# A change to a kernel

A Trainium2 kernel in raw Bass. Each change is traced through the code before it is run; then its result is given, and at the end why.

## The inputs

From the reference program:

~~~python
D_MODEL = 1024
BATCH = 1
SEQ = 256
DEPTH = 1
CHUNK = 64
CONV_CH = D_MODEL
CONV_K = 31
D_INNER = 2 * D_MODEL
HEAD_DIM = 64
N_HEADS = D_INNER // HEAD_DIM
N_GROUPS = 8
HEADS_PER_GROUP = N_HEADS // N_GROUPS
D_STATE = 128
SSM_CONV_K = 4
XBC_CH = D_INNER + 2 * N_GROUPS * D_STATE
FFN_HIDDEN = ((8 * D_MODEL // 3 + 255) // 256) * 256
RMS_EPS = 1e-6
LN_EPS = 1e-5
OFF_Z = 2 * CONV_CH
OFF_XBC = OFF_Z + D_INNER
OFF_DT = OFF_XBC + XBC_CH
OFF_GATE = OFF_DT + N_HEADS
IN_COLS = OFF_GATE + 2 * D_MODEL
LRU_HEADS = 16
LRU_HEAD_DIM = 64
D_LRU = LRU_HEADS * LRU_HEAD_DIM
SC_GROUPS = 8
SC_GROUP_DIM = 64
D_SC = SC_GROUPS * SC_GROUP_DIM
D_MIX = D_LRU + D_SC
D_IN = 2 * D_LRU + 3 * D_SC
LRU_CONV_WIDTH = 4
SC_CONV_WIDTH = 3
RG_C = 8.0
D_FF = 3 * D_MODEL
FFN_CONV_WIDTH = 3
EPS = 1e-6
_drawn_inputs = setup_inputs
def setup_inputs(seed=0):
    out = dict(first_inputs(seed))
    for name, value in second_inputs(seed + 1).items():
        if name != "x":
            out[name + "_2"] = value
    return out
def setup_inputs(seed=0):
    import zlib
    import numpy as np
    out = dict(_drawn_inputs(seed))
    spreads = {}
    factors = {'gate_b': 8.0,
     'glu_b': 4.783,
     'conv_ln_b': 5.726,
     'conv_pw_b': 3.452,
     'ssm_conv_b': 2.689,
     'norm1_g_2': 5.926,
     'lru_conv_b_2': 27.568,
     'lru_ba_2': 64.0,
     'lru_bx_2': 64.0,
     'norm2_g_2': 46.376,
     'final_g_2': 7.493}
    for name, (base, spread) in spreads.items():
        noise = np.random.default_rng([zlib.crc32(name.encode()), seed]).standard_normal(out[name].shape)
        drawn = base * np.exp(spread * noise) if base else spread * noise
        out[name] = jnp.asarray(drawn.astype(out[name].dtype))
    for name, factor in factors.items():
        out[name] = (out[name] * factor).astype(out[name].dtype)
    return out
~~~

## The kernel

This version passes the check below. Parts that the changes do not touch are left out, as marked.

~~~python
from contextlib import ExitStack
import numpy as np
import concourse.bass as bass
from concourse import mybir
F32 = mybir.dt.float32
F32R = mybir.dt.float32r
ALU = mybir.AluOpType
ACT = mybir.ActivationFunctionType
P = 128
T = 256
D = 1024
KD = D // P
TT = T // P
PIECE = 8 * P
RING = 8
LEAD = 6
UP_LEAD = 8
LRU_LEAD = 10
# ... lines 19 to 24 left out
HD = 64
# ... lines 26 to 28 left out
KF = FFN // P
# ... lines 30 to 52 left out
UP1 = MIX0 + KD
DOWN1 = UP1 + 2 * KF
LRUX0 = DOWN1 + KF
SC0 = LRUX0 + KD
# ... lines 57 to 68 left out
APART = (1, 2, 3, 4, 5)
PARAMS = [("mix_pre_g", KD), ("glu_b", 2 * KD), ("conv_dw_w", KD * CONV_K), ("conv_dw_b", KD),
          ("conv_ln_g", KD), ("conv_ln_b", KD), ("conv_pw_b", KD), ("ssm_conv_w", 32 * SSM_K),
          ("ssm_conv_b", 32), ("d_skip", 16), ("ssm_norm_g", 16), ("gate_b", 2 * KD), ("mix_post_g", KD),
          ("ffn_pre_g", KD), ("ffn_post_g", KD), ("norm1_g_2", KD), ("lru_conv_w_2", KD * LRU_K),
# ... lines 74 to 93 left out
        turn = dict(zip(IN_AT + OUT_AT, packed[0] + packed[1]))
# ... lines 95 to 104 left out
def split_order(p, turn=0):
# ... lines 106 to 109 left out
class Count:
    def __init__(self, sem):
        self.sem, self.n, self.turn = sem, 0, None
    def value(self):
        return self.n if self.turn is None else self.n + self.per * self.turn
    def up(self, instruction):
        instruction.then_inc(self.sem, 1)
        self.n += 1
        return self.value()
    def enter(self, turn, per):
        self.turn, self.per, self.start = turn, per, self.n
    def leave(self, turns):
        assert self.n - self.start == self.per, (self.n - self.start, self.per)
        self.n, self.turn = self.start + self.per * turns, None
def hybrid_kernel(nc, x_in, weights, params_in, w_dt, lru_w, consts, out):
    cs_dram = nc.dram_tensor("cs_dram", [HEADS + HPG, T], F32).ap()
    stack = ExitStack()
    with stack:
        def sb(name, shape, dt=F32, scope=stack):
            return scope.enter_context(nc.sbuf_tensor(name, shape, dt))
        def sem(name):
            return stack.enter_context(nc.semaphore(name))
# ... lines 132 to 136 left out
        h_lo, h_hi = h[:, :, 0:T], h[:, :, T:2 * T]
# ... lines 138 to 190 left out
        stage3 = sb("stage3", [P, 2, T], scope=s4)
        m_apart = sb("m_apart", [P, len(APART) - 2, 2 * T], F32R, s4)
# ... lines 193 to 200 left out
        sc_sum = sb("sc_sum", [P, T], scope=s5)
# ... lines 202 to 213 left out
        A = [stack.enter_context(nc.psum_tensor(f"A{i}", [P, 512], F32)) for i in range(4)]
        B = stack.enter_context(nc.psum_tensor("B", [P, 4, 512], F32))
        sums = A[3][:, 0:TT]
        rstd = A[3][:, T:2 * T]
        def acc_out(m):
            return B[:, m % 4, (m // 4) * T:(m // 4 + 1) * T]
        def down1_done(m):
            return DOWN1 + 2 * KD + (DOWN1_REST * m + DOWN1_REST - 1) // 8 + 1
# ... lines 222 to 236 left out
        up1_sums, up1_rstd = B[:, 3, 0:TT], B[:, 3, T:2 * T]
# ... lines 238 to 240 left out
        down_sums, down_rstd = B[:, 1, 0:TT], B[:, 1, T:2 * T]
# ... lines 242 to 244 left out
        mix_x = {k: hid[:, KD + k, :] for k in APART}
        mix_m = {k: hid[:, 2 * KD + k, :] for k in APART}
        down_x = {k: h[:, k, :] for k in APART}
        down_m = {k: m_apart[:, i - 2, :] if i > 1 else m_stage[:, :] if i else hid[:, KF, :] for i, k in enumerate(APART)}
        mix_apart, down_apart = B[:, 0, 0:T], B[:, 3, 0:T]
# ... lines 250 to 261 left out
        hi_ready, lo_ready, pieces_done = sem("hi_ready"), sem("lo_ready"), sem("pieces_done")
# ... lines 263 to 279 left out
        yt_ready, first_tap = sem("yt_ready"), sem("first_tap")
        conv_operand_ready, mixed_ready = sem("conv_operand_ready"), sem("mixed_ready")
        m_copied = sem("m_copied")
        conv_high, conv_low = sem("conv_high"), sem("conv_low")
        conv_sum_ready, centred, conv_norm, mix_drained = (
            sem("conv_sum_ready"), sem("centred"), sem("conv_norm"), sem("mix_drained"))
        x_new, lru_w_loaded, c_ready, sp_exp = sem("x_new"), sem("lru_w_loaded"), sem("c_ready"), sem("sp_exp")
        copied, xp_ready, bd_ready, bd_drained, a_ready, m2_ready, mult_ready, gelu_ready = (
            sem("copied"), sem("xp_ready"), sem("bd_ready"), sem("bd_drained"), sem("a_ready"), sem("m2_ready"),
            sem("mult_ready"), sem("gelu_ready"))
        sc_copied, tap_ready, conv2_ready = sem("sc_copied"), sem("tap_ready"), sem("conv2_ready")
        lru_tap, sc_ready, lru_ready = sem("lru_tap"), sem("sc_ready"), sem("lru_ready")
        sc_x_used = sem("sc_x_used")
        sc_high, sc_low, sc_free = sem("sc_high"), sem("sc_low"), sem("sc_free")
        out_ready, stored = sem("out_ready"), sem("stored")
        half_copied, up_half = sem("half_copied"), sem("up_half")
        output_done = sem("output_done")
        early_scaled = sem("early_scaled")
        weighted, pool_out = sem("weighted"), sem("pool_out")
# ... lines 299 to 305 stand in the diff
            return par[:, bass.ds(c + AT[name], 1)]
        block = stack.enter_context(nc.Block())
        @block.sync
        def _(sp_):
            def load_x(quarter):
                ks = slice(quarter * 2, quarter * 2 + 2)
                sp_.dma_start(x[:, ks, :], x_in[:, ks, :]).then_inc(x_loaded[quarter], 16)
            def load_first_piece(half_w, landed):
                at = slice(half_w * PIECE // 2, (half_w + 1) * PIECE // 2)
                sp_.dma_start(raw[:, 0, at], weights[0, :, 0, at]).then_inc(landed, 16)
            load_x(0)
            load_first_piece(0, first_half)
            load_x(1)
            load_x(2)
            load_first_piece(1, loaded[0])
            load_x(3)
            sp_.dma_start(cst[:, 0:2 * P], consts[:, 0:2 * P]).then_inc(const_loaded, 16)
            for p, src in enumerate(stream_order()):
                if p == 0:
# ... lines 325 to 376 left out
            for c in range(DVE_OUT, KD):
                pool.wait_ge(weighted, c + 1)
                nc.gpsimd.tensor_tensor(m_wide[:, c, :], m_wide[:, c, :], rs, ALU.mult).then_inc(pool_out, 1)
        @block.tensor
        def _(pe):
            mm = nc.tensor.matmul
            def tile(slot, j, hi, lo, dst, first, last, free=False):
                wh = w_hi[:, slot, j * P:(j + 1) * P]
                wl = w_lo[:, slot, j * P:(j + 1) * P]
                mm(dst, wh, lo, start=first, stop=False, skip_group_check=free)
                mm(dst, wh, hi, start=False, stop=False, skip_group_check=free)
                return mm(dst, wl, hi, start=False, stop=last, skip_group_check=free)
            def native_loaded(p, turn=0):
                pe.wait_ge(loaded[p % RING], 16 * (p // RING + 1) + 16 * turn)
            def native_piece(p, dst, operand, ready=None):
                native_loaded(p)
                for k in range(KD):
                    if ready is not None:
# ... lines 395 to 406 stand in the diff
                ins.then_inc(pieces_done, 1)
            def wide_piece(p, turn, bank):
                pe.wait_ge(lo_ready, split_order(p, turn))
                for k in range(KD):
                    mm(bank, w_hi[:, p % RING, k * P:(k + 1) * P], h[:, k, :], start=k == 0, stop=False,
                       skip_group_check=True)
                    ins = mm(bank[:, 0:T], w_lo[:, p % RING, k * P:(k + 1) * P], h_hi[:, k, :], start=False,
                             stop=k == KD - 1, skip_group_check=True)
                ins.then_inc(pieces_done, 1)
            def clear_accumulators():
                for b in range(4):
                    mm(B[:, b, 0:TT], zero[:, :], zero[:, 0:TT], start=True, stop=False, skip_group_check=True)
            def two_pieces(p, bank0, bank1, hi, lo, ready, n):
                pe.wait_ge(lo_ready, split_order(p + 1))
                for k in range(KD):
                    pe.wait_ge(ready, n + k + 1)
                    for j, bank in enumerate((bank0, bank1)):
                        ins = tile((p + j) % RING, k, hi[:, k, :], lo[:, k, :], bank, k == 0, k == KD - 1)
                        if k == KD - 1:
                            ins.then_inc(pieces_done, 1)
            def residual_sums(summed_n, squares_n, norm_bank):
                pe.wait_ge(squares_summed, summed_n)
                for t in range(TT):
                    mm(norm_bank[:, t:t + 1], sq_sum[:, 0, t * P:(t + 1) * P], ones[:, 0:1], start=t == 0, stop=False,
                       skip_group_check=True)
                pe.wait_ge(squares_ready, squares_n + KD)
                for t in range(TT):
                    ins = mm(norm_bank[:, t:t + 1], sq_wide[:, KD - 1, t * P:(t + 1) * P], ones[:, 0:1], start=False,
                             stop=True, skip_group_check=True)
                ins.then_inc(sums_ready, 1)
            def spread_residual(summed_n, norm_n, squares_n, bank, after=8, norm_bank=A[3]):
                residual_sums(summed_n, squares_n, norm_bank)
                stay_clocked(bank, 4)
                spread_scale(norm_n, norm_bank)
                stay_clocked(bank, after)
            def apart_residual(p, n, bank, evacuated, summed_n, norm_n, squares_n, norm_bank, xs, ms, apart):
                pe.wait_ge(lo_ready, split_order(p))
                pe.wait_ge(x_low, n * len(APART))
                pe.wait_ge(m_copied, evacuated)
                for i, k in enumerate(APART):
                    if i == 2:
                        residual_sums(summed_n, squares_n, norm_bank)
                    tile(p % RING, k, xs[k][:, T:], xs[k][:, 0:T], bank, i == 0, False, True)
                spread_scale(norm_n, norm_bank)
                pe.wait_ge(m_low, n * len(APART))
                for k in APART:
                    ins = tile(p % RING, k, ms[k][:, T:], ms[k][:, 0:T], apart, k == APART[0], k == APART[-1], True)
                ins.then_inc(m_products, 1)
            def scaled_four(p, operand, summed_n, norm_n, banks, norm_bank):
                pe.wait_ge(lo_ready, split_order(p + 3))
                for k in range(KD):
                    at = slice(k * P, (k + 1) * P)
                    pe.wait_ge(stage_hi, operand + k + 1)
                    for j in range(k in APART, 4):
                        mm(banks[j], w_hi[:, (p + j) % RING, at], h_hi[:, k, :], start=k == 0 and j > 0, stop=False,
                           skip_group_check=True)
                        mm(banks[j], w_lo[:, (p + j) % RING, at], h_hi[:, k, :], start=False, stop=False,
                           skip_group_check=True)
                    pe.wait_ge(operand_ready, operand + k + 1)
                    for j in range(k in APART, 4):
                        ins = mm(banks[j], w_hi[:, (p + j) % RING, at], h_lo[:, k, :], start=False, stop=k == KD - 1,
# ... lines 468 to 477 stand in the diff
                    ins = mm(bank[:, t:t + 1], sq_sum[:, 0, t * P:(t + 1) * P], ones[:, 0:1], start=True, stop=True)
                ins.then_inc(sums_ready, 1)
            def spread_scale(n, bank=A[3]):
                pe.wait_ge(scale_ready, n)
                for t in range(TT):
                    ins = nc.tensor.transpose(bank[:, T + t * P:T + (t + 1) * P], scale[:, t:t + 1].to_broadcast([P, P]), ident)
                ins.then_inc(rstd_ready, 1)
            def stay_clocked(bank, n):
                for _ in range(n):
                    mm(bank, zero[:, :], zero[:, :].unsqueeze(1).to_broadcast([P, 4, P]), start=True, stop=True,
                       skip_group_check=True)
            pe.wait_ge(constants_written, 4)
            stay_clocked(A[2][:, :], 12)
            gained_x = v[:, :, PAD:]
            pe.wait_ge(first_half, 16)
            for k in range(KD):
                if k == KD // 2:
                    native_loaded(GLU0)
# ... lines 496 to 499 left out
            for k in range(KD):
                if k == 3:
                    pe.wait_ge(const_loaded, 16)
                    summed_squares(1, B[:, 3, :])
                if k == 6:
                    spread_scale(1, B[:, 3, :])
# ... lines 506 to 513 left out
            for c in range(1, KD):
                for j in range(2):
                    if c >= 2:
                        pe.wait_ge(pairs_drained, c - 1)
                    p, dst = GLU0 + 2 * c + j, A[2 * (c % 2) + j][:, 0:T]
                    if p in NATIVE:
                        native_piece(p, dst, hf, staged if p == GLU0 + 2 else None)
                    else:
                        chunk_piece(p, 0, dst, h_hi, h_lo, 0 if p == GLU0 + 4 else None)
# ... lines 523 to 526 left out
            def step_transposes():
# ... lines 528 to 530 left out
                for n, src in enumerate([dtw[0:HEADS, 0, 0:P], dtw[0:HEADS, 0, P:T], dtw[0:HEADS, 1, 0:P],
# ... lines 532 to 536 left out
            def single(p, o, turn=0, g=0):
# ... lines 538 to 541 left out
                chunk_piece(p, turn, ring_bank(o), h_hi, h_lo)
# ... lines 543 to 577 left out
            def y_scale(g):
                spread_scale(g + 2)
            def out_piece(p, turn, g, c, between=None):
                native_loaded(p, turn)
                pe.wait_ge(scale_read, g + 2)
                for m in range(KD):
                    if between is not None and m == KD // 2:
# ... lines 585 to 616 left out
            summed_squares(2)
            out_piece(TAIL0, 0, g, 0)
            spread_scale(10)
# ... lines 620 to 622 left out
            for m in range(2, KD):
# ... lines 624 to 627 left out
                chunk_piece(PW0 + m, 0, ring_bank(64 + m), conv_hi, conv_lo)
            pe.wait_ge(mix_drained, KD - 1)
            two_pieces(MIX0, ring_bank(72), ring_bank(73), h_hi, h_lo, operand_ready, KD)
            for m in range(2, KD):
# ... lines 632 to 635 left out
                chunk_piece(MIX0 + m, 0, ring_bank(72 + m), h_hi, h_lo)
            apart_residual(UP1, 1, UP1_BANKS[0], KD - 1, 3, 11, 2 * KD, B[:, 3, :], mix_x, mix_m, mix_apart)
            scaled_four(UP1, 2 * KD, 4, 12, UP1_BANKS, B[:, 3, :])
            chunk_piece(UP1 + 6, 0, UP1_BANKS[6], h_hi, h_lo)
            pe.wait_ge(rs_ready, 1)
            chunk_piece(UP1 + 7, 0, UP1_BANKS[7], h_hi, h_lo)
            def ring_pair(j, turn):
                pe.wait_ge(staged, turn * 4 + (STAGED_FFN1 + j - 3))
                for half_ in range(2):
                    wide_piece(UP1 + 2 * j + half_, turn, UP1_WIDE[2 * (j % 4) + half_])
# ... lines 646 to 657 left out
            def down_turns(p, turns, operand, drained_by_now, drained_n):
                for n in range(turns * KD):
# ... lines 660 to 663 left out
                    if m == 0:
                        pe.wait_ge(operand_ready, i * 8 + (operand + 8))
# ... lines 666 to 669 left out
            down_turns(DOWN1, 2, done1, staged, STAGED_FFN1 + KF - 3)
            for n in range(DOWN1_REST * KD):
                p = DOWN1 + 2 * KD + n // 8
# ... lines 673 to 682 left out
            apart_residual(LRUX0, 2, LRU_BANKS[0], KD + 5, 5, 13, 4 * KD, B[:, 1, :], down_x, down_m, down_apart)
            ops = done1 + KF
            def block_gates(c):
# ... lines 686 to 691 left out
                lo, hi = slice(0, HD), slice(HD, P)
                for q in (c, c + 1):
                    for rows, gate_rows, input_rows in ((lo, lo, hi), (hi, hi, lo)):
# ... lines 695 to 697 left out
            scaled_four(LRUX0, ops, 6, 14, LRU_BANKS, A[3])
            chunk_piece(LRUX0 + 6, 0, LRU_BANKS[6], h_hi, h_lo)
            pe.wait_ge(rs_ready, 2)
            chunk_piece(LRUX0 + 7, 0, LRU_BANKS[7], h_hi, h_lo)
            block_gates(0)
            consumed = sc_copied, sc_x_used, sc_ready
            for n in range(3 * KSC):
# ... lines 705 to 708 left out
                chunk_piece(SC0 + n, 0, sc_bank(n), h_hi, h_lo)
# ... lines 710 to 712 left out
            for c in range(KD):
# ... lines 714 to 719 left out
                chunk_piece(LRUG0 + c, 0, GATE_BANKS[c % 4], h_hi, h_lo)
# ... lines 721 to 731 left out
            for m in range(KD):
# ... lines 733 to 736 left out
                for k in range(KD):
                    if m == 0:
                        pe.wait_ge(operand_ready, ops + k + 1)
                    ins = tile(p % RING, k, h_hi[:, k, :], h_lo[:, k, :], acc_out(m), False, False, True)
# ... lines 741 to 744 left out
            for k in range(KD):
# ... lines 746 to 753 left out
                if k == 2:
                    spread_scale(15)
            ops += KD
            def up2_pair(j, turn):
                for half_ in range(2):
                    chunk_piece(UP2 + 2 * j + half_, turn, UP2_BANKS[2 * j + half_], h_hi, h_lo)
            chunk_piece(UP2 + 4, 0, UP2_BANKS[4], h_hi, h_lo, ops)
            chunk_piece(UP2 + 5, 0, UP2_BANKS[5], h_hi, h_lo)
# ... lines 762 to 776 left out
            spread_residual(8, 16, 7 * KD, B[:, 2, :], 0, norm_bank=B[:, 1, :])
# ... lines 778 to 781 left out
        def _(act):
            F = nc.scalar.activation
            own = Count(act_steps)
            def split_hi(p, turn=0):
# ... lines 786 to 793 left out
                F(w_hi[:, s, :], raw[:, s, :], ACT.Copy).then_inc(hi_ready, 1)
            def split_neg(p, turn=0):
# ... lines 796 to 798 left out
                n = own.up(F(w_hi[:, s, :], raw[:, s, :], ACT.Copy))
                act.wait_ge(act_steps, n)
                F(w_lo[:, s, :], w_hi[:, s, :].bitcast(F32), ACT.Copy, scale=-1.0).then_inc(neg_ready, 1)
            def split_stage(n, dst, turn=0, per=0):
                act.wait_ge(staged, n + 1 + per * turn)
                F(dst, stage[:, n % 2, :], ACT.Copy).then_inc(stage_hi, 1)
# ... lines 805 to 808 left out
            for k in range(KD):
                act.wait_ge(staged, k + 1)
                F(h_hi[:, k, :], hf[:, k, :], ACT.Copy).then_inc(stage_hi, 1)
            act.wait_ge(rstd_ready, 1)
            F(rs, up1_rstd, ACT.Copy).then_inc(first_scale, 1)
# ... lines 814 to 849 left out
            def drain_input(s, o, p, turn):
                act.wait_ge(pieces_done, p + 1 + 8 * turn)
                if s < 4:
                    F(ubuf[:, s, SSM_K - 1:], ring(o), ACT.Copy).then_inc(drained, 1)
# ... lines 854 to 876 left out
            def exponents(g):
                act.wait_ge(csrow_loaded, 16 * g + 16)
                for b, (k, cols) in enumerate(((2, slice(0, P)), (4, slice(P, T)), (3, slice(P, T)))):
# ... lines 880 to 957 left out
            def conv_operand(c):
# ... lines 959 to 961 left out
                F(conv_hi[:, c, :], acc[:, c, :], ACT.Copy).then_inc(conv_high, 1)
# ... lines 963 to 982 left out
            def mixed_high(m):
                act.wait_ge(mixed_ready, m + 1)
                F(h_hi[:, m, :], mixed[:, m, :], ACT.Copy).then_inc(stage_hi, 1)
# ... lines 986 to 991 left out
            def copy_and_square(src, dst_copy, dst_square):
                F(dst_square, src, ACT.Square).then_inc(squares_ready, 1)
                F(dst_copy, src, ACT.Copy).then_inc(m_copied, 1)
            def x_part(k, gain, parts):
                F(parts[k][:, T:], x[:, k, :], ACT.Identity, scale=col(gain, k)).then_inc(x_high, 1)
            def m_part(k, n, parts):
                act.wait_ge(gains_ready, n + 1)
                act.wait_ge(m_copied, n * KD + k + 1)
                F(parts[k][:, T:], m_wide[:, k, :], ACT.Identity, scale=gains[:, n, k:k + 1]).then_inc(m_high, 1)
            for m in range(KD):
                split_hi(MIX0 + m + LEAD)
                if m < len(APART):
                    x_part(APART[m], "ffn_pre_g", mix_x)
                act.wait_ge(pieces_done, MIX0 + m + 1)
                copy_and_square(A[(72 + m) % 3][:, 0:T], m_wide[:, m, :], sq_wide[:, m, 0:T])
                if m in APART:
                    m_part(m, 0, mix_m)
            def residual_squares(n, first=0, end=0):
                for c in range(KD):
                    for p in splits_before(c, out2_done, first, end - 1):
                        split_hi(p + LEAD)
                    act.wait_ge(x_new, n + c + 1)
# ... lines 1014 to 1021 stand in the diff
                for p in ahead:
# ... lines 1023 to 1029 stand in the diff
                split_hi(p + 1 + UP_LEAD, turn)
                act.wait_ge(staged, n + 1)
                F(dst, stage[:, (p // 2) % 2, :], ACT.Copy).then_inc(stage_hi, 1)
            def ffn_wide_pair(j, i, n, dst):
                p = UP1 + 2 * j
                for half_ in range(2):
                    act.wait_ge(pieces_done, p + half_ + 1 + 8 * i)
                    F(stage3[:, half_, :], UP1_WIDE[2 * (j % 4) + half_][:, T:2 * T],
                      ACT.Copy).then_inc(up_half, 1)
                    if 2 * j + half_ + UP_LEAD < 2 * KF + 8:
                        split_hi(p + half_ + UP_LEAD, i)
                    if half_ == 0:
                        act.wait_ge(scaled, n - (STAGED_FFN1 - 1))
                        F(stage2[:, j % 2, :], stage2[:, j % 2, :], ACT.Silu).then_inc(gate_ready, 1)
                act.wait_ge(staged, n + 1)
                F(dst, stage[:, j % 2, :], ACT.Copy).then_inc(stage_hi, 1)
            split_hi(UP1 + UP_LEAD)
            for j in range(4):
                ffn_pair(UP1 + 2 * j, 0, staged_n + j, hid_hi[:, j, :])
                if j < 3:
                    split_hi(UP1 + 2 * j + 2 + UP_LEAD)
# ... lines 1051 to 1060 left out
            act.wait_ge(pieces_done, DOWN1)
            for k in APART:
                x_part(k, "norm1_g_2", down_x)
            def split_rest_hi(m):
                for p in splits_before(m, down1_done, DOWN1 + UP_LEAD - LEAD, LRUX0):
                    split_hi(p + LEAD)
            for m in range(KD):
                if m == 0:
                    split_rest_hi(0)
                if ends_piece(m):
                    act.wait_ge(pieces_done, down1_done(m))
                else:
                    act.wait_ge(output_done, outputs_ended(m))
                if m == KD - 1:
                    copy_and_square(DOWN_BANKS[m][:, 0:T], m_wide[:, m, :], sq_wide[:, m, 0:T])
                else:
                    F(m_wide[:, m, :], DOWN_BANKS[m][:, T:2 * T], ACT.Copy).then_inc(half_copied, 1)
                    if m:
                        split_rest_hi(m)
                    act.wait_ge(m_copied, KD + m + 1)
                    F(sq_wide[:, m, 0:T], m_wide[:, m, :], ACT.Square).then_inc(squares_ready, 1)
                    if m in APART:
                        m_part(m, 1, down_m)
            act.dma_start(bd[:, :, :, :], lru_w).then_inc(lru_w_loaded, 16)
# ... lines 1085 to 1091 stand in the diff
                  bias=col("lru_conv_b_2", c)).then_inc(lru_tap, 1)
            def lru_gates(c):
                act.wait_ge(bd_ready, c // 2 + 1)
                own.up(F(rg[:, c, :], gate_bank(c), ACT.Sigmoid, bias=col("lru_ba_2", c)))
                lo, hi = slice(0, HD), slice(HD, P)
                own.up(F(ig[lo, c, :], input_bank(c)[hi], ACT.Sigmoid, bias=bias_x[hi, c:c + 1]))
                F(ig[hi, c, :], input_bank(c)[lo], ACT.Sigmoid, bias=bias_x[lo, c:c + 1]).then_inc(bd_drained, 1)
            for c in range(KD):
                split_hi(LRUX0 + c + LRU_LEAD)
                lru_first_tap(c)
                if c >= 2:
                    lru_gates(c - 2)
            for n in range(3 * KSC):
                if SC0 + n + LRU_LEAD < OUT2:
                    split_hi(SC0 + n + LRU_LEAD)
                if n in (2, 3):
                    lru_gates(KD - 4 + n)
                if 4 <= n < 8:
                    act.wait_ge(c_ready, 1)
# ... lines 1111 to 1119 left out
            for c in range(KD):
                act.wait_ge(scaled, KF + c + 1)
                F(stage2[:, c % 2, :], stage2[:, c % 2, :], ACT.Gelu_apprx_tanh).then_inc(gelu_ready, 1)
                if 1 <= c <= KSC:
                    act.wait_ge(sc_free, 1)
                    F(sc_hi[:, c - 1, :], sc[:, c - 1, :], ACT.Copy).then_inc(sc_high, 1)
# ... lines 1126 to 1128 left out
            for c in range(KD):
                act.wait_ge(lru_ready, c + 1)
                F(h_hi[:, c, :], lru[:, c, :], ACT.Copy).then_inc(stage_hi, 1)
# ... lines 1132 to 1139 left out
            for k in range(KD):
                act.wait_ge(staged, staged_n + k + 1)
                F(h_hi[:, k, :], staging(k), ACT.Copy).then_inc(stage_hi, 1)
            staged_n += KD
            F(rs, rstd, ACT.Copy).then_inc(rs_ready, 1)
            def hid2_high(n, b):
                act.wait_ge(staged, n + (staged_n + 1))
                at = slice(n, n + 1) if isinstance(n, int) else bass.ds(n, 1)
                F(hid_hi[:, at, :].rearrange("p a t -> p (a t)"), stage[:, b, :], ACT.Copy).then_inc(stage_hi, 1)
# ... lines 1149 to 1172 left out
            tap = (stage2, stage3)
# ... lines 1174 to 1188 left out
            F(rs, pool_rstd, ACT.Copy).then_inc(last_scale, 1)
# ... lines 1190 to 1193 left out
        def _(dve):
            V = nc.vector
            own = Count(dve_steps)
            def after(value):
                dve.wait_ge(dve_steps, value)
# ... lines 1199 to 1204 left out
            def operand_low(n, src, hi, lo):
                dve.wait_ge(stage_hi, n + 1)
                V.tensor_tensor(lo, src, hi.bitcast(F32), ALU.subtract).then_inc(operand_ready, 1)
# ... lines 1208 to 1210 left out
            def taps(c, ks, bias=None, start=None):
# ... lines 1212 to 1220 left out
                for n, k in enumerate(ks):
                    dst = parts[n % 2]
                    if n == 0 and start == "sum":
                        ins = V.scalar_tensor_tensor(dst, vs(k), w(k), sum_of(c), ALU.mult, ALU.add)
                    elif n < 2 and start:
                        b = bias if n == 0 else None
                        ins = V.tensor_scalar(dst, vs(k), w(k), b, ALU.mult,
                                              ALU.add if b is not None else ALU.bypass)
                    else:
                        after(last[n % 2])
                        ins = V.scalar_tensor_tensor(dst, vs(k), w(k), dst, ALU.mult, ALU.add)
# ... lines 1232 to 1274 left out
            for k in range(KD):
                V.scalar_tensor_tensor(hf[:, k, :], x[:, k, :], col("mix_pre_g", k), up1_rstd, ALU.mult,
                                       ALU.mult).then_inc(staged, 1)
            for k in range(KD // 2):
                operand_low(k, hf[:, k, :], h_hi[:, k, :], h_lo[:, k, :])
# ... lines 1280 to 1297 left out
            for k in range(KD // 2, KD):
                operand_low(k, hf[:, k, :], h_hi[:, k, :], h_lo[:, k, :])
# ... lines 1300 to 1311 left out
            def log1p_last(t1, t2, dst):
                after(own.up(V.scalar_tensor_tensor(dst, t2, 1.0, t1, ALU.add, ALU.mult)))
# ... lines 1314 to 1395 left out
            def y_normed(g, read=None):
                dyn = not isinstance(g, int)
                dve.wait_ge(rstd_ready, g + 2)
                if read is not None:
                    dve.wait_ge(pieces_done, read)
                for c in range(2):
                    w = dcol("ssm_norm_g", g * 2 + c) if dyn else col("ssm_norm_g", g * 2 + c)
                    ins = V.scalar_tensor_tensor(yn[:, c, :], y[:, c, :], w, rstd, ALU.mult, ALU.mult)
# ... lines 1404 to 1414 left out
            def group_turn(g, los, read=None, turn=0, more=True, first=True):
                los = list(los)
                def lo(n=1):
# ... lines 1418 to 1420 left out
                if first:
                    conv_inputs(g, (0, 1))
                    lo()
                    conv_inputs(g, (2, 3))
                lo()
# ... lines 1426 to 1430 left out
                if not first:
                    lo()
# ... lines 1433 to 1443 left out
                lo()
# ... lines 1445 to 1449 left out
                lo(1 if first else 2)
# ... lines 1451 to 1454 left out
                if looped:
                    lo()
                    y_mean(g)
                else:
                    y_mean(g)
                    lo()
# ... lines 1461 to 1465 left out
                lo()
                y_normed(g, read)
                lo(len(los))
# ... lines 1469 to 1482 left out
            def ahead(base, count):
                return [base + n + LEAD for n in range(count) if base + n + LEAD not in NATIVE]
            group_turn(0, ahead(TURN0, 6 + EARLY), first=False)
            with dve.Fori(0, GROUPS - 2) as i:
                own.enter(i, 4 * (SSM_K - 2) + len(LONG_TAPS) + 1 + 2 + 1)
                group_turn(i + 1, ahead(LOOP0, 8), i * 8 + (LOOP0 + OUT_AT[1] + 1), i)
                own.leave(GROUPS - 2)
            g = GROUPS - 1
            group_turn(g, ahead(GATES0, 8), GATES0 + OUT_AT[1] + 1, more=False)
# ... lines 1492 to 1516 left out
            for c in range(KD + 2):
                if c < KD:
                    V.scalar_tensor_tensor(acc[:, c, :], acc[:, c, :], col("conv_ln_g", c), rstd, ALU.mult,
# ... lines 1520 to 1530 left out
            for m in range(KD + 2):
# ... lines 1532 to 1534 left out
                        dve.wait_ge(mixed_ready, m - 1)
                    own.up(V.tensor_tensor(stage[:, m % 2, :], acc_out(m), gates[:, KD + m, :], ALU.mult))
                    V.scalar_tensor_tensor(stage2[:, m % 2, :], A[(64 + m) % 3][:, 0:T], col("conv_pw_b", m),
                                           gates[:, m, :], ALU.add, ALU.mult).then_inc(mix_drained, 1)
                if 1 <= m <= KD:
                    after(own.value() - (m < KD))
                    dve.wait_ge(mix_drained, m)
                    V.tensor_tensor(mixed[:, m - 1, :], stage[:, (m - 1) % 2, :], stage2[:, (m - 1) % 2, :],
                                    ALU.add).then_inc(mixed_ready, 1)
                if m < KD:
                    split_lo(PW0 + m + LEAD)
                if m >= 2:
                    operand_low(hi_n + m - 2, mixed[:, m - 2, :], h_hi[:, m - 2, :], h_lo[:, m - 2, :])
            hi_n += KD
            def x_part_low(k, i, n, gain, parts):
                dve.wait_ge(x_high, n * len(APART) + i + 1)
                V.scalar_tensor_tensor(parts[k][:, 0:T], x[:, k, :], col(gain, k), parts[k][:, T:].bitcast(F32),
                                       ALU.mult, ALU.subtract).then_inc(x_low, 1)
            def m_part_low(k, n, parts):
# ... lines 1554 to 1563 stand in the diff
                dve.wait_ge(apart_added, n)
            V.tensor_tensor(gains[:, 0, :], col("mix_post_g", 0, KD), col("ffn_pre_g", 0, KD), ALU.mult).then_inc(gains_ready, 1)
            V.tensor_tensor(gains[:, 1, :], col("ffn_post_g", 0, KD), col("norm1_g_2", 0, KD), ALU.mult).then_inc(gains_ready, 1)
            def residual_scaled(sums_n, norm_n, gain, next_gain, hi_n, copied_n, sums, rstd):
                moment_of(sums_n, D, RMS_EPS, sums).then_inc(mean_ready, 1)
                dve.wait_ge(rstd_ready, norm_n)
                last = []
                for c in range(KD + 2):
                    if c < KD:
                        dve.wait_ge(m_copied, copied_n + c + 1)
                        last.append(own.up(V.scalar_tensor_tensor(m_wide[:, c, :], m_wide[:, c, :], col(gain, c),
                                                                  rstd, ALU.mult, ALU.mult)))
                    for k in (0,) if c == 0 else range(max(c - 1, 1), min(c, KD)):
                        after(last[k])
                        V.tensor_tensor(x[:, k, :], x[:, k, :], m_wide[:, k, :], ALU.add).then_inc(x_new, 1)
                    if c >= 2:
                        dve.wait_ge(stage_hi, hi_n + c - 1)
                        V.scalar_tensor_tensor(h_lo[:, c - 2, :], x[:, c - 2, :], col(next_gain, c - 2),
                                               h_hi[:, c - 2, :].bitcast(F32), ALU.mult,
                                               ALU.subtract).then_inc(operand_ready, 1)
            def normed_operand(norm_n, gain, hi_n):
                dve.wait_ge(rstd_ready, norm_n)
                for k in range(KD + 2):
                    if k >= 2:
                        operand_low(hi_n + k - 2, staging(k - 2), h_hi[:, k - 2, :], h_lo[:, k - 2, :])
                    if k < KD:
                        if k >= 4:
                            dve.wait_ge(operand_ready, hi_n + k - 3)
                        V.scalar_tensor_tensor(staging(k), x[:, k, :], col(gain, k), rstd, ALU.mult,
                                               ALU.mult).then_inc(staged, 1)
            for c in range(KD):
                split_lo(MIX0 + c + LEAD)
                if c < KD - 2:
                    add_square(sq_wide, 2 * KD, c)
                if c < len(APART):
                    x_part_low(APART[c], c, 0, "ffn_pre_g", mix_x)
                if c == KD - 2:
                    add_next_to_last(sq_wide, 2 * KD)
# ... lines 1602 to 1608 stand in the diff
            moment_of(13, D, RMS_EPS, up1_sums).then_inc(mean_ready, 1)
            hi_n += KD
            def lru_rates():
                dve.wait_ge(sp_exp, 1)
                log1p_first(sp[:, 1, :], sp[:, 2, :], sp[:, 3, :], sp[:, 4, :], sp[:, 5, :])
                log1p_powers(sp[:, 3, :], sp[:, 5, :], (13, 11, 9, 7, 5, 3))
                log1p_last(sp[:, 2, :], sp[:, 3, :], sp[:, 6, :])
                n = own.up(V.tensor_scalar(sp[:, 2, :], col("lru_lambda_2", 0, KD), -1.0, 0.0, ALU.mult, ALU.max))
                after(n)
                n = own.up(V.tensor_tensor(sp[:, 3, :], sp[:, 2, :], sp[:, 6, :], ALU.add))
                after(n)
                V.tensor_scalar(sp[:, 7, :], sp[:, 3, :], -RG_C, None, ALU.mult).then_inc(c_ready, 1)
            def ffn_pair(p, turn, pair, hi, lo):
                b = (p // 2) % 2
                banks = UP1_BANKS[(p - UP1) % 8:(p - UP1) % 8 + 2]
                dve.wait_ge(pieces_done, p + 1 + 8 * turn)
                dve.wait_ge(staged, pair + (STAGED_FFN1 - 1))
                if pair == 0:
                    add_apart(1, stage3[:, 0, :], banks[0])
                V.tensor_tensor(stage2[:, b, :], stage3[:, 0, :] if pair == 0 else banks[0], rs, ALU.mult).then_inc(scaled, 1)
                split_lo(p + UP_LEAD, turn)
                dve.wait_ge(pieces_done, p + 2 + 8 * turn)
                dve.wait_ge(operand_ready, pair + (hi_n - 1))
                n = own.up(V.tensor_tensor(stage[:, b, :], banks[1], rs, ALU.mult))
# ... lines 1633 to 1635 left out
                split_lo(p + 1 + UP_LEAD, turn)
                dve.wait_ge(stage_hi, pair + (hi_n + 1))
                V.tensor_tensor(lo, stage[:, b, :], hi.bitcast(F32), ALU.subtract).then_inc(operand_ready, 1)
            def ffn_wide_pair(j, turn, pair, hi, lo):
                p, b = UP1 + 2 * j, j % 2
                for half_ in range(2):
                    dve.wait_ge(up_half, pair * 2 + (half_ - 7))
                    whole = own.up(V.tensor_tensor(stage3[:, half_, :], UP1_WIDE[2 * (j % 4) + half_][:, 0:T],
                                                   stage3[:, half_, :], ALU.add))
                    if half_ == 0:
                        dve.wait_ge(staged, pair + (STAGED_FFN1 - 1))
                        after(whole)
                        V.tensor_tensor(stage2[:, b, :], stage3[:, 0, :], rs, ALU.mult).then_inc(scaled, 1)
                        split_lo(p + UP_LEAD, turn)
                    else:
                        dve.wait_ge(operand_ready, pair + (hi_n - 1))
                        after(whole)
                        n = own.up(V.tensor_tensor(stage[:, b, :], stage3[:, 1, :], rs, ALU.mult))
                        after(n)
                dve.wait_ge(gate_ready, pair + (KD + 1))
                V.tensor_tensor(stage[:, b, :], stage2[:, b, :], stage[:, b, :], ALU.mult).then_inc(staged, 1)
                split_lo(p + 1 + UP_LEAD, turn)
                dve.wait_ge(stage_hi, pair + (hi_n + 1))
                V.tensor_tensor(lo, stage[:, b, :], hi.bitcast(F32), ALU.subtract).then_inc(operand_ready, 1)
            dve.wait_ge(rs_ready, 1)
            for j in range(4):
                ffn_pair(UP1 + 2 * j, 0, j, hid_hi[:, j, :], hid_lo[:, j, :])
            with dve.Fori(1, UP1_TURNS) as i:
                own.enter(i - 1, 12)
                for j in range(4):
                    at = bass.ds(i * 4 + j, 1)
                    ffn_wide_pair(j, i, i * 4 + j, hid_hi[:, at, :].rearrange("p a t -> p (a t)"),
                                  hid_lo[:, at, :].rearrange("p a t -> p (a t)"))
                own.leave(UP1_TURNS - 1)
            for j in range(4 * UP1_TURNS, KF):
                ffn_wide_pair(j, 0, j, hid_hi[:, j, :], hid_lo[:, j, :])
            hi_n += KF
            staged_n += KF
# ... lines 1674 to 1683 stand in the diff
                if c:
                    add_square(sq_wide, 4 * KD, c - 1)
                if c:
                    split_rest_lo(c)
                if c - 1 in APART:
# ... lines 1689 to 1695 stand in the diff
            moment_of(15, D, RMS_EPS).then_inc(mean_ready, 1)
            for p in range(LRUX0 + LEAD + 2, LRUX0 + LRU_LEAD):
                split_lo(p)
            hi_n += KD
            after(own.up(V.memset(u2[:, :, 0:LRU_K - 1], 0.0)))
            dve.wait_ge(rs_ready, 2)
            def lru_input(c):
                dve.wait_ge(pieces_done, LRUX0 + c + 1)
                if c >= 2:
                    dve.wait_ge(xp_ready, c - 1)
                if c == 0:
                    add_apart(2, sc_sum[:, :], LRU_BANKS[0])
                V.tensor_tensor(u2[:, c % 2, LRU_K - 1:], LRU_BANKS[c] if c else sc_sum[:, :], rs,
                                ALU.mult).then_inc(copied, 1)
            def lru_conv(c):
                dve.wait_ge(lru_tap, c + 1)
                for k in range(LRU_K - 1):
                    if k:
# ... lines 1714 to 1723 left out
            split_lo(LRUX0 + LRU_LEAD)
            lru_conv(1)
            split_lo(LRUX0 + 1 + LRU_LEAD)
            for c in range(2, KD):
                lru_input(c)
                split_lo(LRUX0 + c + LRU_LEAD)
# ... lines 1730 to 1733 left out
            for n_ in range(3 * KSC):
# ... lines 1735 to 1740 left out
                if n_ >= 2:
                    split_lo(SC0 + n_ + LRU_LEAD - 2)
                if j == 1:
# ... lines 1744 to 1752 left out
                    n = own.up(V.tensor_scalar(sc_sum[:, :], prod[:, 0, 1:1 + T], col("sc_conv_w_2", k * SC_K), None,
                                               ALU.mult))
                    for q in range(1, SC_K):
                        after(n)
                        n = own.up(V.scalar_tensor_tensor(sc_sum[:, :], prod[:, 0, 1 + q:1 + q + T],
                                                          col("sc_conv_w_2", k * SC_K + q), sc_sum[:, :], ALU.mult,
                                                          ALU.add))
                    after(n)
                    n = own.up(V.tensor_tensor(sc_sum[:, :], sc_sum[:, :], rs, ALU.mult))
                if j == 2:
                    dve.wait_ge(pieces_done, SC0 + n_ + 1)
                    after(n)
                    V.tensor_tensor(sc[:, k, :], sc_sum[:, :], sc_bank(n_), ALU.mult).then_inc(sc_ready, 1)
# ... lines 1766 to 1802 left out
            for c in range(KD):
                operand_low(hi_n + c, lru[:, c, :], h_hi[:, c, :], h_lo[:, c, :])
# ... lines 1805 to 1835 left out
            tap = (stage2, stage3)
# ... lines 1837 to 1898 left out
            for c in range(0, DVE_OUT, 2):
                dve.wait_ge(weighted, c + 2)
                V.tensor_tensor(m_wide[:, c:c + 2, :], m_wide[:, c:c + 2, :], down_rstd.unsqueeze(1).to_broadcast([P, 2, T]),
# ... lines 1902 to 1976 left out
def kernel(**inputs):
# ... lines 1978 to 1982 left out
    for j, name in enumerate(("lru_wa_2", "lru_wx_2")):
# ... lines 1984 to 2004 left out
~~~

## The check

Each version is built for the chip and then run in the instruction-level simulator with its race detector on. The run must end, and the outputs must be finite and agree with the reference within bounds. A version can fail by a data race, a semaphore race, a deadlock, NaN or inf, wrong values, a read of memory that it has not written, or a refusal by the build. The simulator fills memory that was never written with NaN and refuses most reads of bytes that still belong to an earlier tile.

## Change 1, to the kernel above

~~~diff
--- before.py
+++ after.py
@@ -299,7 +299,7 @@
         last_scale = sem("last_scale")
         gains_ready, x_high, x_low, m_high, m_low = (
             sem("gains_ready"), sem("x_high"), sem("x_low"), sem("m_high"), sem("m_low"))
-        m_products, m_scaled, apart_added = sem("m_products"), sem("m_scaled"), sem("apart_added")
+        m_products, m_taken, m_scaled, apart_added = sem("m_products"), sem("m_taken"), sem("m_scaled"), sem("apart_added")
         def col(name, c, n=1):
             return par[:, AT[name] + c:AT[name] + c + n]
         def dcol(name, c):
@@ -395,12 +395,14 @@
                         pe.wait_ge(ready, k + 1)
                     ins = mm(dst, raw[:, p % RING, k * P:(k + 1) * P], operand[:, k, :], start=k == 0, stop=k == KD - 1)
                 ins.then_inc(pieces_done, 1)
-            def chunk_piece(p, turn, dst, hi, lo, operand=None):
+            def chunk_piece(p, turn, dst, hi, lo, operand=None, half_way=None):
                 if p in LOW:
                     pe.wait_ge(low_added[(p - LOOP0) % RING], 16 * low_turn(p) + 16 * turn)
                 else:
                     pe.wait_ge(lo_ready, split_order(p, turn))
                 for k in range(KD):
+                    if half_way is not None and k == KD // 2:
+                        half_way()
                     if operand is not None:
                         pe.wait_ge(operand_ready, operand + k + 1)
                     ins = tile(p % RING, k, hi[:, k, :], lo[:, k, :], dst, k == 0, k == KD - 1)
@@ -468,10 +470,9 @@
                                  skip_group_check=True)
                         if k == KD - 1:
                             ins.then_inc(pieces_done, 1)
-                summed_squares(summed_n, norm_bank)
-                chunk_piece(p + 4, 0, banks[4], h_hi, h_lo)
-                spread_scale(norm_n, norm_bank)
-                chunk_piece(p + 5, 0, banks[5], h_hi, h_lo)
+                pe.wait_ge(m_scaled, norm_n // 2 - 5)
+                chunk_piece(p + 4, 0, banks[4], h_hi, h_lo, half_way=lambda: summed_squares(summed_n, norm_bank))
+                chunk_piece(p + 5, 0, banks[5], h_hi, h_lo, half_way=lambda: spread_scale(norm_n, norm_bank))
             def summed_squares(n, bank=A[3]):
                 pe.wait_ge(squares_summed, n)
                 for t in range(TT):
@@ -1014,8 +1015,11 @@
                     F(sq_wide[:, c, 0:T], x[:, c, :], ACT.Square).then_inc(squares_ready, 1)
                 for p in range(max(end - 1, 0), end):
                     split_hi(p + LEAD)
-            def scaled_operand(n, gain, norm_n, scale_of_token, ahead):
+            def scaled_operand(n, gain, norm_n, scale_of_token, ahead, apart, products):
                 for c in range(KD):
+                    if c == 3:
+                        act.wait_ge(m_products, norm_n // 2 - 5)
+                        F(products, apart, ACT.Copy).then_inc(m_taken, 1)
                     act.wait_ge(x_new, n + c + 1)
                     F(h_hi[:, c, :], x[:, c, :], ACT.Identity, scale=col(gain, c)).then_inc(stage_hi, 1)
                     F(sq_wide[:, c, 0:T], x[:, c, :], ACT.Square).then_inc(squares_ready, 1)
@@ -1023,7 +1027,8 @@
                     split_hi(p)
                 act.wait_ge(rstd_ready, norm_n)
                 F(rs, scale_of_token, ACT.Copy).then_inc(rs_ready, 1)
-            scaled_operand(0, "ffn_pre_g", 12, up1_rstd, range(UP1 + LEAD, UP1 + UP_LEAD))
+            scaled_operand(0, "ffn_pre_g", 12, up1_rstd, range(UP1 + LEAD, UP1 + UP_LEAD), mix_apart,
+                           stage3[:, 0, :])
             def ffn_pair(p, turn, n, dst):
                 act.wait_ge(scaled, n - (STAGED_FFN1 - 1))
                 F(stage2[:, (p // 2) % 2, :], stage2[:, (p // 2) % 2, :], ACT.Silu).then_inc(gate_ready, 1)
@@ -1085,7 +1090,8 @@
             at = slice(AT["lru_bx_2"], AT["lru_bx_2"] + KD)
             act.dma_start(bias_x[0:HD, :], params_in[HD:P, at]).then_inc(lru_w_loaded, 16)
             act.dma_start(bias_x[HD:P, :], params_in[0:HD, at]).then_inc(lru_w_loaded, 16)
-            scaled_operand(KD, "norm1_g_2", 14, rstd, range(LRUX0 + LEAD, LRUX0 + LRU_LEAD))
+            scaled_operand(KD, "norm1_g_2", 14, rstd, range(LRUX0 + LEAD, LRUX0 + LRU_LEAD), down_apart,
+                           sc_sum[:, :])
             def lru_first_tap(c):
                 act.wait_ge(copied, c + 1)
                 F(xp[:, c, 0:T], u2[:, c % 2, LRU_K - 1:], ACT.Identity, scale=col("lru_conv_w_2", c * LRU_K + LRU_K - 1),
@@ -1554,10 +1560,9 @@
                 dve.wait_ge(m_high, n * len(APART) + APART.index(k) + 1)
                 V.scalar_tensor_tensor(parts[k][:, 0:T], m_wide[:, k, :], gains[:, n, k:k + 1],
                                        parts[k][:, T:].bitcast(F32), ALU.mult, ALU.subtract).then_inc(m_low, 1)
-            def m_products_scaled(n, dst, rstd, apart):
-                dve.wait_ge(m_products, n)
-                after(own.up(V.tensor_copy(dst, rstd)))
-                V.tensor_tensor(dst, apart, dst, ALU.mult).then_inc(m_scaled, 1)
+            def m_products_scaled(n, dst, rstd):
+                dve.wait_ge(m_taken, n)
+                V.tensor_tensor(dst, dst, rstd, ALU.mult).then_inc(m_scaled, 1)
             def add_apart(n, dst, bank):
                 dve.wait_ge(m_scaled, n)
                 V.tensor_tensor(dst, bank, dst, ALU.add).then_inc(apart_added, 1)
@@ -1602,7 +1607,7 @@
                 if c - 1 in APART:
                     m_part_low(c - 1, 0, mix_m)
             residual_scaled(12, 11, "mix_post_g", "ffn_pre_g", hi_n, 0, up1_sums, up1_rstd)
-            m_products_scaled(1, stage3[:, 0, :], up1_rstd, mix_apart)
+            m_products_scaled(1, stage3[:, 0, :], up1_rstd)
             sum_squares(sq_wide, 3 * KD)
             for p in range(UP1 + LEAD, UP1 + UP_LEAD):
                 split_lo(p)
@@ -1674,10 +1679,12 @@
             def split_rest_lo(c):
                 for p in splits_before(c, down1_done, DOWN1 + UP_LEAD - LEAD, LRUX0):
                     split_lo(p + LEAD)
+                    if p == DOWN1 + KD - 1:
+                        for i, k in enumerate(APART):
+                            x_part_low(k, i, 1, "norm1_g_2", down_x)
+                    if p == DOWN1 + KD + 1:
+                        lru_rates()
             split_rest_lo(0)
-            for i, k in enumerate(APART):
-                x_part_low(k, i, 1, "norm1_g_2", down_x)
-            lru_rates()
             for c in range(KD - 1):
                 dve.wait_ge(half_copied, c + 1)
                 V.tensor_tensor(m_wide[:, c, :], m_wide[:, c, :], DOWN_BANKS[c][:, 0:T], ALU.add).then_inc(m_copied, 1)
@@ -1689,7 +1696,7 @@
                     m_part_low(c - 1, 1, down_m)
             add_next_to_last(sq_wide, 4 * KD)
             residual_scaled(14, 13, "ffn_post_g", "norm1_g_2", hi_n, KD, down_sums, down_rstd)
-            m_products_scaled(2, sc_sum[:, :], down_rstd, down_apart)
+            m_products_scaled(2, sc_sum[:, :], down_rstd)
             sum_squares(sq_wide, 5 * KD)
             for p in range(LRUX0 + LEAD, LRUX0 + LEAD + 2):
                 split_lo(p)
~~~

### Trace

1. Hunks in order.
- Semaphore `m_taken` is added.
- `chunk_piece` gets `half_way`, called before k == 4.
- `scaled_four` gains `pe.wait_ge(m_scaled, norm_n // 2 - 5)`. It moves `summed_squares` into the middle of piece p+4 and `spread_scale` into the middle of p+5.
- `scaled_operand` (ScalarE) waits `m_products` at c == 3 and copies the apart bank to `products`, raising `m_taken`. The two calls pass `mix_apart` (B bank 0) with `stage3[:, 0, :]`, and `down_apart` (B bank 3) with `sc_sum`.
- `m_products_scaled` (VectorE) waits `m_taken` and multiplies `dst` in place by `rstd`. Its two calls drop an argument.
- `x_part_low` and `lru_rates` move into `split_rest_lo`, at p == DOWN1+7 and p == DOWN1+9.

2. Threshold arithmetic. norm_n = 12 gives 12 // 2 - 5 = 1, and norm_n = 14 gives 2. `m_products` is raised once per `apart_residual`, so it reads 1 and then 2. `m_taken` and `m_scaled` also rise once per call. `add_apart(n)` waits `m_scaled` at 1 and 2, the same numbers. Each semaphore has one incrementing engine and only rises, so no wait can be met by a different increment.

3. Can ScalarE block for ever at c == 3? `m_products` is raised by TensorE at the end of `apart_residual`. That function waits `lo_ready`, `x_low`, `m_copied`, the sums, `scale_ready` 11 and `m_low` 5. `m_low` comes from `m_part_low`, before `residual_scaled` in VectorE's order, and needs `m_high`, which ScalarE raised in the MIX loop. `scale_ready` 11 follows `moment_of(12, ...)`, the first act of `residual_scaled`. The maker of the scale is in left-out lines, but the old code already had ScalarE waiting at c = 0 for `x_new`, which needs `rstd_ready` 11. So that scale cannot come from ScalarE after this point. TensorE reaches `ins.then_inc(m_products, 1)` without any `stage_hi` of this phase. The wait ends; the second call has the same shape with 13 and `m_low` 10.

4. VectorE meanwhile. At c = 5 of `residual_scaled` it waits `stage_hi` at hi_n+4, which is ScalarE's c = 3 write, made after the copy. It stalls until then and continues. After c = 9 it waits `m_taken`, already sent. No cycle.

5. TensorE's new wait. `m_scaled` comes after VectorE's last `operand_ready`, which needs only `stage_hi` and not p+4. Piece p+4 then waits `lo_ready` for UP1+4, whose split was made in the MIX loop (`split_lo(MIX0 + c + LEAD)` reaches UP1+5). In the LRU phase `splits_before(..., LRUX0)` with `+ LEAD` reaches LRUX0+5. Halfway through p+4 `squares_summed` is needed. `sum_squares` follows `m_products_scaled` and needs ScalarE's squares c = 0..7, which depend on `x_new` and, from c = 3, on the `m_products` wait of step 3. Halfway through p+5, `scale_ready` 12 needs `moment_of(13)`, after `split_lo` of UP1+6 and UP1+7. Their slots were last held by UP1-2 and UP1-1, already consumed. For LRUX0+6 and +7 the same holds. ScalarE's `split_hi` of LRUX0+8 and +9 needs pieces LRUX0 and +1, finished in the k = 7 trip of `scaled_four`. No instruction waits on the second half of its own piece.

6. Does `half_way` break the open accumulation? The Trainium skill's PSUM page says that a first matmul clears the written-bits over its whole bank on the quadrants written. `summed_squares` uses start=True on `norm_bank` while `banks[4]` is open after k = 0..3. If `banks[4]` lay in that bank, the k = 4 matmul would overwrite. The bank lists are left out, but the old order has VectorE read the sums while TensorE runs all of p+4, and ScalarE read the rstd while it runs p+5 and p+6. Only piece 7 is preceded by `pe.wait_ge(rs_ready, 1)` (2 for LRU). The skill counts a read beside a TensorE write in one bank and quadrant as a collision, so banks 4, 5 and 6 are apart from the norm bank in a version that passes. The two groups do not meet.

7. Bank conflicts of the new ScalarE read. In the first phase it reads B bank 0 while TensorE may write `banks[0..3]` for k up to 2; k = 3 waits for a `stage_hi` raised after the copy. The old VectorE read of the same `apart` began after the last `operand_ready` with the k = 7 matmuls still unordered against it, so those four banks exclude it. VectorE reads `up1_rstd` in B bank 3 meanwhile, and in the second phase `down_rstd` in B bank 1 while ScalarE reads B bank 3. Different banks both times.

8. What did the old `squares_summed` wait cover ahead of p+4 that is now too late? It covered VectorE's last reads of `apart` and the old rstd. The new `m_scaled` wait follows the in-place multiply, the last read of that rstd, and that multiply follows `m_taken`, ScalarE's read of `apart`. Both readers are finished before `banks[4]` is written, even if it shares their bank.

9. The norm bank: its sums and rstd are rewritten only after `squares_summed` and `scale_ready`, both after `m_scaled`. This closes too.

10. Destination bytes. ScalarE writes `stage3[:, 0, :]` or `sc_sum` earlier than VectorE did. The write waits `m_products`, which follows TensorE's earlier matmuls and VectorE's five `m_part_low`; `x_new` orders further VectorE work. What VectorE still touches, `m_wide`, `x`, `h_lo`, `h_hi`, `par` and the norm bank, is live in both orders, as `m_wide` serves to the end of the kernel. Overlays between scopes are in left-out lines, and no printed line shows an overlap. ScalarE's next write of `stage3`, in `ffn_wide_pair`, waits `pieces_done` and comes after `add_apart`, through `scaled` and the gate chain.

11. Operands. Copy from PSUM to fp32 SBUF on ScalarE is legal. The multiply has one PSUM input (`rstd`) and one SBUF input, in place at the same elements. `dst` is written under `m_taken` before it is read, and `add_apart` waits `m_scaled`. The value is apart times rstd, as before.

12. Moved `x_part_low`. KF = 2816/128 = 22, so LRUX0 = DOWN1+22, and the range starts at DOWN1+2, so DOWN1+7 and DOWN1+9 lie in it. Every p must be yielded once, since each is a needed split. `down1_done(0)` = DOWN1+16+0+1 = DOWN1+17, far past what p = DOWN1+9 needs, so both should fall in the c = 0 call; the body of `splits_before` is left out. `x_high` is raised by ScalarE before `split_rest_hi(0)`, after `pieces_done` DOWN1, so h is free of the up products and the wait ends.

13. Moved `lru_rates`: who raises `sp_exp`? It is not printed. ScalarE's m = 0 trip shows no such instruction between `split_rest_hi(0)` and `act.wait_ge(m_copied, KD + 1)`. The old VectorE raised that `m_copied` only after `lru_rates`, so `sp_exp` precedes the printed loop. VectorE pausing there holds no cycle. Its `own` counts are taken at build time outside a hardware loop and stay consistent.

14. Weighing. No printed line gives a fault. The riskiest access is VectorE's read of the old rstd in the in-place multiply, with p+4 pulled ahead of the squares, closed by `pe.wait_ge(m_scaled, norm_n // 2 - 5)`. The remaining doubt is the hidden overlays and bank lists. The forecast is a pass.

Verdict before the run: it passes the check (chance of passing: 86 in 100).

### Result

The version passed the check. It also gave the right result on a Trainium2 chip.

## Why change 1 passed

A near version failed with a data race:

~~~text
PsumBankConflict: PSUM bank conflict (core 0): PE WRITE(B) and the earlier DVE READ(B) both use PSUM bank 5, partitions 0-31, and nothing orders them: the earlier instruction is DVE instruction #959 and engine PE is only synchronized with DVE instructions through #958.
Prior Instruction I-9305 : DVE TensorTensor wait:S[m_taken]>=2 out=[dt.float32@sc_sum_set:[[256, 128], [1, 256]]] in=[dt.float32@sc_sum_set:[[256, 128], [1, 256]], dt.float32@B_set+768:[[2048, 128], [1, 256]]] op=AluOpType.mult  update:S[m_scaled]++1
[cut]
~~~

From that version to this one:

~~~diff
--- before.py
+++ after.py
@@ -471,4 +471,5 @@
                         if k == KD - 1:
                             ins.then_inc(pieces_done, 1)
+                pe.wait_ge(m_scaled, norm_n // 2 - 5)
                 chunk_piece(p + 4, 0, banks[4], h_hi, h_lo, half_way=lambda: summed_squares(summed_n, norm_bank))
                 chunk_piece(p + 5, 0, banks[5], h_hi, h_lo, half_way=lambda: spread_scale(norm_n, norm_bank))
~~~

The weak place is the first half of piece `p + 4`. The old code ran `summed_squares(summed_n, norm_bank)`, with its wait on `squares_summed`, before `chunk_piece(p + 4, ...)`. VectorE issues `sum_squares` after `m_products_scaled`, so that wait also covered its read of the old rstd. Now the squares' wait comes only at k == 4, and matmuls k = 0 to 3 of `p + 4` would start under nothing newer than the last `operand_ready`. The line that closes this is `pe.wait_ge(m_scaled, norm_n // 2 - 5)`, which gives 1 for norm 12 and 2 for norm 14.

The near version lacks only that line. Its message names the multiply that waits `m_taken` >= 2 and reads B+768. That offset is `down_rstd`, `B[:, 1, T:2 * T]`, the second PSUM bank after A's four (bank 5, counted from 0). PE was synchronized only through DVE #958, and the read is #959. The PE write is likely a matmul of `p + 4`, because in that call `summed_squares` writes A[3], not B. The message does not print the PE instruction, and `LRU_BANKS` is left out.

The rule is the message's, and the Trainium skill's PSUM page agrees: a TensorE write and a VectorE access in one bank and quadrant must be ordered. `m_scaled` rises on that very multiply, which itself follows ScalarE's `m_taken` copy of `apart`, so both readers are finished.

The trace in hindsight. The forecast was right. Step 8 decided it: it asked what the removed early `squares_summed` wait had covered, and answered with the old rstd read and the `apart` read, which the near version's message confirms for the rstd in the second call. Recounted: the thresholds 1 and 2, `stage_hi` hi_n+4 at c = 5, UP1+5 and LRUX0+5 as last splits, KF = 22, `down1_done(0)` = DOWN1+17. Steps 6 and 7 inferred the left-out bank lists from the old order. Step 10 left scope overlays open, step 12 the body of `splits_before`, and step 13 the raiser of `sp_exp`. The pass settles these for the simulator, and the right result on the chip agrees.

To carry over. When a wait is moved into the middle of a matmul piece, list every earlier instruction on the signalling engine that the wait also covered, and check that the piece's first write still waits for PSUM reads in its bank.
